# A change to a kernel

A Trainium2 kernel in raw Bass. Each change is traced through the code before it is run; then its result is given, and at the end why.

## The inputs

From the reference program:

~~~python
D_MODEL = 1024
BATCH = 1
SEQ = 256
DEPTH = 1
N_MEM = 256
D_MIX = D_MODEL
D_MLSTM = D_MIX // 2
N_MLSTM_HEADS = 4
MLSTM_HEAD_DIM = D_MLSTM // N_MLSTM_HEADS
MLSTM_CHUNK = 128
CONV_WIDTH = 5
D_GMLP = D_MIX - D_MLSTM
N_GMLP_GROUPS = 4
GMLP_GROUP_DIM = D_GMLP // N_GMLP_GROUPS
GMLP_CHUNK = 128
N_GATES = 4 * N_MLSTM_HEADS
PROJ_COLS = 4 * D_MLSTM + N_GATES + 2 * D_GMLP
N_XATTN_HEADS = 4
XATTN_HEAD_DIM = D_MODEL // N_XATTN_HEADS
N_EXPERT_GROUPS = 4
EXPERTS_PER_GROUP = 8
N_EXPERTS = N_EXPERT_GROUPS * EXPERTS_PER_GROUP
TOP_K_IN_GROUP = 2
D_EXPERT = D_MODEL // 2
MOE_BLOCK = 128
RMS_EPS = 1e-6
LN_EPS = 1e-5
NEG_INIT = -1e30
DEPTH_2 = 2
N_BRANCHES = 3
NORM_EPS = 1e-6
D_HYENA = 512
HYENA_EMB_DIM = 33
HYENA_FILTER_ORDER = 64
HYENA_FAST_DECAY_PCT = 0.3
HYENA_SLOW_DECAY_PCT = 1.5
HYENA_DECAY_TARGET = 1e-2
GLA_HEADS = 4
GLA_KEY_DIM = 512
GLA_VALUE_DIM = 512
GLA_HEAD_K = GLA_KEY_DIM // GLA_HEADS
GLA_HEAD_V = GLA_VALUE_DIM // GLA_HEADS
GLA_CHUNK = 64
def setup_inputs(seed=0):
    out = dict(first_inputs(seed))
    for name, value in second_inputs(seed + 1).items():
        if name != "x":
            out[name + "_2"] = value
    return out
def setup_inputs(seed=0):
    import zlib
    import numpy as np
    out = dict(_drawn_inputs(seed))
    spreads = {}
    factors = {'conv_b': 4.993, 'b_rg': 8.0, 'ln_v_b': 5.698}
    for name, (base, spread) in spreads.items():
        noise = np.random.default_rng([zlib.crc32(name.encode()), seed]).standard_normal(out[name].shape)
        drawn = base * np.exp(spread * noise) if base else spread * noise
        out[name] = jnp.asarray(drawn.astype(out[name].dtype))
    for name, factor in factors.items():
        out[name] = (out[name] * factor).astype(out[name].dtype)
    return out
~~~

## The kernel

This version passes the check below. Parts that the changes do not touch are left out, as marked.

~~~python
import concourse.bass as bass
from concourse import mybir
import contextlib
import numpy as np
F32 = mybir.dt.float32
F32R = mybir.dt.float32r
BF16 = mybir.dt.bfloat16
I32 = mybir.dt.int32
ALU = mybir.AluOpType
ACT = mybir.ActivationFunctionType
AX = mybir.AxisListType
T = 256
# ... lines 13 to 16 left out
U_MOE = 33
GROUPS = 16
UNITS_PER_GROUP = 12
U_B2 = U_MOE + GROUPS * UNITS_PER_GROUP
LAYER = [("v", 4), ("g", 4), ("pool", 4), ("qk0", 2), ("lr", 1), ("qk", 6), ("hy", 12), ("pb", 12), ("gb", 12),
         ("hb", 12), ("wo", 8), ("ffn", 66)]
L_AT, _n = {}, 0
for _name, _w in LAYER:
    L_AT[_name] = _n
    _n += _w
L_CHUNKS = _n
N_UNITS = U_B2 + (2 * L_CHUNKS + 1) // 2
PAR = {}
# ... lines 30 to 39 left out
N_PAR = _n
# ... lines 41 to 111 left out
    def up(self, *event):
        self.n += self.step
        if event:
            assert self.at.setdefault(event, self.n) == self.n, (self.sem.name, event)
        return self.sem, self.step
# ... lines 117 to 125 left out
    def wait_ge(self, sem, value):
        if self.met.get(sem.name, 0) < value:
            self.met[sem.name] = value
            if self.engine:
                self.engine.wait_ge(sem, value)
    def then_inc(self, sem, step):
        return self
# ... lines 133 to 136 left out
    def activation(self, *a, **k):
        return self.engine.activation(*a, **k) if self.engine else self
    def preload_act_table_set(self, name):
        return self.engine.preload_act_table_set(name) if self.engine else self
    def tensor_tensor(self, *a):
        return self.engine.tensor_tensor(*a) if self.engine else self
# ... lines 143 to 162 left out
    def dma_start(self, *a):
        return self.engine.dma_start(*a) if self.engine else self
# ... lines 165 to 182 left out
R = 7
# ... lines 184 to 187 left out
B2 = 2 * U_B2
MAGIC = 1.5 * 2.0 ** 23
C1, C2 = 6.28125, float(np.float32(2 * np.pi - 6.28125))
C3 = float(np.float32(2 * np.pi - 6.28125 - np.float64(np.float32(C2))))
PI_LO = float(np.nextafter(np.float32(np.pi), np.float32(0)))
# ... lines 193 to 199 stand in the diff
             "ewr": TABLES_FREE, "ek1": K1_FREE, "ez": U_B2, "ew0": U_B2 - 4, "ew1": U_B2, "ew2": U_B2}
FIRST_HOMES = {33: "ek1", 34: "egs", 35: "ez", 36: "ef2", 37: "ef1", 38: 5, 40: 6, 41: "eha", 42: "ela", 43: 0, 39: "ext",
               44: 1, 45: "ew0", 46: 2, 47: 3, 48: 4, 49: "ew1", 50: "ew2", 51: "ewr"}
def homes():
    home = {u: u % R for u in range(U_MOE)}
    home.update(FIRST_HOMES)
    follow, u = {}, max(FIRST_HOMES) + 1
    for v in range(U_MOE, U_B2):
        slot = home[v]
        if u < LAST_UNIT.get(slot, N_UNITS):
            home[u] = slot
            follow[v] = u
            u += 1
    assert u == U_B2 + R
    for u in range(u, N_UNITS):
        home[u] = home[u - R]
    return home, follow
# ... lines 217 to 228 left out
class Memory:
    def __init__(self, nc):
# ... lines 231 to 233 left out
        self.X = fix("X", [128, 2, 1024])
        HA_AT = fix.o
        self.HA = fix("HA", [128, 8, 256], F32R)
        LA_AT = fix.o
        self.LA = fix("LA", [128, 8, 256], F32R)
# ... lines 239 to 246 left out
        self.CONS = fix("CONS", [128, N_CON])
        self.SM = fix("SM", [128, 240])
# ... lines 249 to 254 left out
        self.P = [nc.alloc_psum_tensor(f"P{i}", [128, 512], F32) for i in range(8)]
# ... lines 256 to 259 left out
        self.IG = z("IG", [4, 2, 256])
        self.FG = z("FG", [4, 2, 256])
# ... lines 262 to 266 left out
        self.QP = z("QP", [128, 2, 260])
        self.QK = z("QK", [128, 8, 256])
        self.V1 = z("V1", [128, 2, 4, 130])
        self.SO = z("SO", [128, 2, 512])
        self.GV = z("GV", [128, 2, 512], keep=False)
        self.HS = z("HS", [128, 2, 512])
        self.GU = z("GU", [128, 4, 256])
# ... lines 274 to 278 left out
        self.MN = z("MN", [128, 2, 512])
        self.KW = z("KW", [128, 2, 2, 128])
# ... lines 281 to 286 stand in the diff
        K1_AT = ZEND - 8192
        WF_AT = Z + 34816
# ... lines 289 to 405 left out
        self.home, self.follow = homes()
# ... lines 407 to 412 left out
        self.bank = {}
        self.held = set()
        self.turn, self.misc = 0, 0
    def con(self, name, a=0, b=None, p=128):
        c = CON[name]
        return self.CONS[0:p, c + a:c + (CON_WIDTH.get(name, 128) if b is None else b)]
    def par(self, name, i=0, p=128, p0=0):
        return self.PARS[p0:p0 + p, PAR[name] + i:PAR[name] + i + 1]
# ... lines 421 to 433 left out
        self.bank[event] = b
# ... lines 435 to 445 left out
def spread(ap, *shape):
# ... lines 447 to 450 left out
class Signals:
    def __init__(self, nc):
        self.every = []
        def signal(name, step=1):
            self.every.append(Signal(nc, name, step))
            return self.every[-1]
        self.stream = signal("stream")
        self.unit = signal("unit")
        self.turned = signal("turned")
        self.turn = signal("turn")
        self.product = signal("product")
# ... lines 462 to 465 left out
        self.square = signal("square")
        self.root = signal("root")
        self.norm_hi = signal("norm_hi")
        self.act_hi = signal("act_hi")
        self.evac = signal("evac")
# ... lines 471 to 473 left out
        self.square_v = signal("square_v")
        self.mean = signal("mean")
        self.rstd = signal("rstd")
# ... lines 477 to 482 stand in the diff
        self.vec = signal("vec")
        self.conv = signal("conv")
# ... lines 485 to 493 left out
        self.landed = {name: signal(f"landed_{name}", 16) for name in (*range(R), *EXTRA)}
        self.x_in, self.x1_in, self.ident_in, self.par_in = (signal(n, 16) for n in ("x_in", "x1_in", "ident_in", "par_in"))
        self.mem0_in, self.mem1_in, self.con_in = (signal(n, 16) for n in ("mem0_in", "mem1_in", "con_in"))
# ... lines 497 to 501 left out
        self.first_in = signal("first_in", 16)
    def lo_of(self, c):
        return self.lo_p if c in LOW_ON_POOL else self.lo
    def counted(self):
# ... lines 506 to 519 stand in the diff
        slot = f"ew{(c - B2) // 2}"
        e.wait_ge(*s.unit[max(u for u in range(U_MOE, U_B2) if m.home[u] == slot)])
    e.activation(m.hi(c), m.raw(c), ACT.Copy).then_inc(*s.hi.up(c))
def hi_halves(e, m, s, first, end):
    for c in range(first, end):
        hi_half(e, m, s, c)
def lo_half(e, m, s, c):
    e.wait_ge(*s.hi[c])
    e.tensor_tensor(m.lo(c), m.raw(c), plain(m.hi(c)), ALU.subtract).then_inc(*s.lo_of(c).up(c))
def lo_halves(e, m, s, first, end):
    for c in range(first, end):
        if c not in LOW_ON_POOL:
            lo_half(e, m, s, c)
def square(e, m, s, x, column, scale, *event, width=512):
    n = s.square.n
    e.wait_ge(s.square.sem, n - 1)
    e.activation(m.JNK[:, n % 2 if n > 1 else 0, 0:width], x, ACT.Square, bias=0.0, scale=scale,
                 accum_out=column).then_inc(*s.square.up(*event))
def mean_square(e, m, s, tag, t, n):
    square(e, m, s, m.X[:, t, n * 512:(n + 1) * 512], m.SM[:, 200 + 2 * t + n:201 + 2 * t + n], (1.0 / D) ** 0.5, tag, t, n)
def rstd_columns(m, t, base):
    return (m.SM[:, base + 8 + 4 * t + i:base + 9 + 4 * t + i] for i in range(4))
def rstd_mean(e, m, s, tag, t, base=200):
    mean, y, a, r = rstd_columns(m, t, base)
    e.tensor_scalar(mean, m.SM[:, base + 2 * t:base + 1 + 2 * t], m.SM[:, base + 1 + 2 * t:base + 2 + 2 * t], EPS,
                    ALU.add, ALU.add).then_inc(*s.mean.up(tag, t))
# ... lines 546 to 557 left out
    e.activation(y, y, ACT.Exp, scale=-0.5).then_inc(*s.root.up(tag, t))
def rstd_root(e, m, s, tag, t, base=200):
    rstd_log(e, m, s, tag, t, base)
    rstd_exp(e, m, s, tag, t, base)
# ... lines 562 to 569 left out
def rstd_end(e, m, s, tag, t, base=200):
    rstd_step(e, m, s, tag, t, base)
    rstd_last(e, m, s, tag, t, base)
def rstd_diagonal(e, m, s, tag, t, before=None):
    mean, y, a, r = rstd_columns(m, t, 200)
    e.wait_ge(*s.rstd[tag, t])
    if before:
        sig, event = before
        e.wait_ge(*sig[event])
    e.tensor_scalar(m.DIAG[:, t, :], m.con("ident"), r, -0.5, ALU.mult, ALU.mult).then_inc(*s.diag.up(tag, t))
def norm_turn(e, m, s, tag, x, t):
    e.wait_ge(*s.diag[tag, t])
    for i in range(2):
        b = 4 + 2 * t + i
        for q in range(4):
            k = 4 * i + q
            for sig, event in m.free[b]:
                e.wait_ge(*sig[event])
            p = e.matmul(m.P[b][:, q * 128:(q + 1) * 128], x[:, t, k * 128:(k + 1) * 128], m.DIAG[:, t, :],
                         start=True, stop=True)
        p.then_inc(*s.turned.up(tag, t, i))
        m.free[b] = [(s.norm_lo, (tag, t, 4 * i + 3))]
def spread_root(e, m, s, tag, b):
    for t in range(2):
        e.wait_ge(*s.diag[tag, t])
        for sig, event in m.free[b]:
            e.wait_ge(*sig[event])
        e.matmul(m.P[b][:, t * 128:(t + 1) * 128], m.con("ones"), m.DIAG[:, t, :], start=True,
                 stop=True).then_inc(*s.product.up("spread", tag, t))
    m.bank["spread", tag] = b
    m.free[b] = [(s.evac, ("spread", tag))]
def root_rows(e, m, s, tag):
    e.wait_ge(*s.product["spread", tag, 1])
    e.activation(m.RB[:, :], m.P[m.bank["spread", tag]][:, 0:256], ACT.Copy).then_inc(*s.evac.up("spread", tag))
def norm_hi(e, m, s, tag, hi, gain, t, i):
    e.wait_ge(*s.turned[tag, t, i])
    for q in range(4):
        k = 4 * i + q
        e.activation(hi[:, k, t * 128:(t + 1) * 128], m.P[4 + 2 * t + i][:, q * 128:(q + 1) * 128], ACT.Copy,
                     scale=m.par(gain, k)).then_inc(*s.norm_hi.up(tag, t, k))
def norm_lo(e, m, s, tag, hi, lo, gain, t, i):
    ta = slice(t * 128, (t + 1) * 128)
    e.wait_ge(*s.norm_hi[tag, t, 4 * i + 3])
    for q in range(4):
        k = 4 * i + q
        e.scalar_tensor_tensor(lo[:, k, ta], m.P[4 + 2 * t + i][:, q * 128:(q + 1) * 128], m.par(gain, k),
                               plain(hi[:, k, ta]), ALU.mult, ALU.subtract).then_inc(*s.norm_lo.up(tag, t, k))
def normed(s, tag, hi, lo):
    return Operand(hi, lo, lambda k, t: (s.norm_hi, (tag, t, k)), lambda k, t: (s.norm_lo, (tag, t, k)))
def stream_t(e, m, s, c, a, freed, kt=8, parts=1):
    hi, lo = m.hi(c), m.lo(c)
    b = m.next_bank(c)
    e.wait_ge(*s.hi[c])
    for q in range(parts):
        out = m.P[b][:, q * 256:(q + 1) * 256]
        for k in range(kt):
            w = slice((q * kt + k) * 128, (q * kt + k + 1) * 128)
            for t in range(2):
                sig, event = a.hi_mark(k, t)
                e.wait_ge(*sig[event])
            for sig, event in m.free[b]:
                e.wait_ge(*sig[event])
            e.matmul(out, hi[:, w], a.hi[:, k, :], start=k == 0, stop=False)
            e.wait_ge(*s.lo_of(c)[c])
            e.matmul(out, lo[:, w], a.hi[:, k, :], start=False, stop=False)
            for t in range(2):
                sig, event = a.lo_mark(k, t)
                e.wait_ge(*sig[event])
            p = e.matmul(out, hi[:, w], a.lo[:, k, :], start=False, stop=k == kt - 1)
    p.then_inc(*s.stream.up(c))
    m.free[b] = [freed]
# ... lines 641 to 694 left out
def stream_tile(e, m, s, c0, j, t, a, freed, pairs=(0, 1, 2, 3)):
    if j == 0:
        m.next_bank((c0, t))
    b = m.bank[c0, t]
    p = rows_part(e, m, s, c0 + j, j, t, b, a, pairs)
    if t == 1:
        p.then_inc(*s.stream.up(c0 + j))
    elif j == 3:
        p.then_inc(*s.stream.up("t0", c0 + j))
    if j == 3:
        m.free[b] = [freed]
QK_CHUNK = (5, 7, 9, 11, 13, 15, 17, 19)
# ... lines 707 to 709 left out
    return slice(t * 128, t * 128 + 128) if d == 0 else slice(t * 128 + 127, (t * 128 - 1) if t else None, -1)
def at_end(ap, d, t):
    i = t * 128 + (127 if d == 0 else 0)
# ... lines 713 to 719 stand in the diff
    fetch(e, m, s, A, 1)
    fetch(e, m, s, A, 2)
# ... lines 722 to 728 stand in the diff
    e.dma_start(m.LNB[:, :], A["ln_b"].partition_broadcast(128)).then_inc(*s.ln_b_in.up(0))
    e.wait_ge(*s.cleared_p["BS"])
# ... lines 731 to 735 left out
def gpsimd_start(e, m, s):
    e.memset(m.QP[:, :, :], 0.0).then_inc(*s.cleared_p.up("QP"))
    e.memset(m.V1[:, :, :, 128:130], 1.0).then_inc(*s.cleared_p.up("V1"))
# ... lines 739 to 746 stand in the diff
        e.wait_ge(*s.vec["centred", t])
        e.wait_ge(*s.ln_g_in[0])
        e.tensor_tensor(v, v, m.LNG[:, :], ALU.mult).then_inc(*s.gained.up("mult", t))
        e.wait_ge(*s.ln_b_in[0])
# ... lines 751 to 781 stand in the diff
    e.wait_ge(*s.func["row scales"])
    for sig, event in m.free[7]:
# ... lines 784 to 788 left out
    p.then_inc(*s.turn.up("columns"))
    m.free[7] = [(s.drain, ("columns",))]
# ... lines 791 to 797 stand in the diff
    tensor_numerators(e, m, s, 0)
    stream_t(e, m, s, 30, mem, (s.evac, ("kx", 5)))
# ... lines 800 to 803 left out
    vx = lambda h, j: stream_rows(e, m, s, range(31 + 4 * h, 35 + 4 * h), j, mem, lambda t: (s.evac, ("vx", h, t)))
# ... lines 805 to 827 left out
    for t in range(2):
        for j in range(4):
            if (t, j) == (1, 3):
                raw_turn(e, m, s, "xattn", 0, [(s.drain, ("mixed", 0, n)) for n in range(2)])
                raw_turn(e, m, s, "xattn", 1, [(s.drain, ("mixed", 1, 0))] * 2, (0,))
            stream_tile(e, m, s, 43, j, t, y, (s.drain, ("mixed", t, 1)), pairs=WO_PAIRS)
def tensor_scores(e, m, s, h):
# ... lines 835 to 851 left out
    p.then_inc(*s.product.up("gate rows", h))
# ... lines 853 to 894 left out
def tensor_spatial(e, m, s, half):
# ... lines 896 to 899 left out
    for g in (2 * half, 2 * half + 1):
        for c in range(2):
            out = m.P[b][:, (g % 2) * 256 + c * 128:(g % 2) * 256 + c * 128 + 128]
            e.wait_ge(*s.gained[c])
            e.matmul(out, m.GV[:, c, g * 128:(g + 1) * 128], m.WST[:, g, :], start=True, stop=False)
            e.wait_ge(*s.b_s_in[0])
            p = e.matmul(out, m.con("ones"), m.BS[:, g, :], start=False, stop=True)
    p.then_inc(*s.product.up("spatial", half))
    m.free[b] = [(s.drain, ("gmlp", 2 * half + 1))]
def scalar_mixer(e, m, s):
    e.preload_act_table_set("natural_log_exp_and_others")
    e.wait_ge(*s.vec["SM"])
# ... lines 912 to 935 stand in the diff
    scalar_conv_in(e, m, s, 0)
    e.wait_ge(*s.square_v[1])
    for t, landed in enumerate((s.mem0_in, s.mem1_in)):
        for n in range(2):
# ... lines 940 to 961 stand in the diff
    scalar_conv_in(e, m, s, 4)
# ... lines 963 to 968 stand in the diff
    e.activation(rt, rt, ACT.Ln, bias=1.0).then_inc(*s.func.up("log f"))
    hi_half(e, m, s, 18)
    scalar_keys_x(e, m, s, 0)
# ... lines 972 to 977 stand in the diff
    e.wait_ge(*s.vec["nc"])
    for d in range(2):
# ... lines 980 to 985 stand in the diff
    scalar_keys_x(e, m, s, 2)
# ... lines 987 to 992 stand in the diff
    scalar_silu(e, m, s, 0)
    scalar_silu(e, m, s, 4)
    hi_half(e, m, s, 26)
    scalar_silu(e, m, s, 2)
    scalar_silu(e, m, s, 6)
    hi_half(e, m, s, 27)
    e.preload_act_table_set("sigmoid_and_others")
    e.wait_ge(*s.evac["o", 1])
    e.activation(m.SO[:, :, :], m.SO[:, :, :], ACT.Sigmoid).then_inc(*s.func.up("so"))
# ... lines 1002 to 1014 stand in the diff
    hi_half(e, m, s, 33)
    scalar_keys_x(e, m, s, 4)
    scalar_weights(e, m, s, 1)
    scalar_state(e, m, s, 0)
    hi_half(e, m, s, 34)
# ... lines 1020 to 1025 left out
    hi_half(e, m, s, 35)
    scalar_state(e, m, s, 1)
    hi_half(e, m, s, 36)
# ... lines 1029 to 1031 left out
    hi_half(e, m, s, 37)
# ... lines 1033 to 1040 left out
    hi_half(e, m, s, 40)
# ... lines 1042 to 1045 left out
    hi_half(e, m, s, 41)
    scalar_values_x(e, m, s, 1)
    hi_halves(e, m, s, 42, 45)
    scalar_heads(e, m, s, 1)
    hi_half(e, m, s, 45)
# ... lines 1051 to 1053 left out
    hi_halves(e, m, s, 46, 49)
    e.wait_ge(*s.drain["mixed", 0, 1])
    mean_square(e, m, s, "xattn", 0, 1)
    hi_halves(e, m, s, 49, 52)
    e.wait_ge(*s.stream["t0", 46])
    norm_hi(e, m, s, "raw xattn", m.HA, "g_xattn", 0, 0)
# ... lines 1060 to 1067 stand in the diff
    e.wait_ge(*s.cleared_p["QP"])
# ... lines 1069 to 1075 stand in the diff
    e.activation(m.KT[:, i, :], m.P[m.bank[KX_CHUNK[i]]][:, 0:256], ACT.Copy).then_inc(*s.evac.up("kx", i))
def scalar_values_x(e, m, s, h):
    for t in range(2):
        e.wait_ge(*s.stream[34 + 4 * h if t else ("t0", 34 + 4 * h)])
        e.activation(m.VN[:, t, h * 512:(h + 1) * 512], m.P[m.bank[31 + 4 * h, t]][:, :],
                     ACT.Copy).then_inc(*s.evac.up("vx", h, t))
def scalar_silu(e, m, s, i):
    e.wait_ge(*s.conv[i + 1])
    e.activation(m.QK[:, i:i + 2, :], m.QK[:, i:i + 2, :], ACT.Silu).then_inc(*s.func.up("silu", i))
# ... lines 1085 to 1089 left out
    e.activation(y, y, ACT.Exp, scale=-0.5).then_inc(*s.func.up("root", *tag))
# ... lines 1091 to 1093 left out
def scalar_state(e, m, s, h):
# ... lines 1095 to 1097 left out
    e.activation(m.CA[:, h % 2, :, 0:129], m.P[m.bank["caug", h]][:, 0:260].rearrange("p (d c) -> p d c", d=2)[:, :, 0:129],
                 ACT.Copy, scale=SC).then_inc(*s.evac.up("caug", h))
# ... lines 1100 to 1109 left out
def scalar_head_square(e, m, s, h):
    e.wait_ge(*s.drain["out", h])
    for t in range(2):
        square(e, m, s, m.HS[:, t, h * 128:(h + 1) * 128], m.SM[:, 4 + h * 2 + t:5 + h * 2 + t], 1.0, "head", h, t, width=128)
def scalar_heads(e, m, s, p):
    e.wait_ge(*s.turn["heads", p])
    e.wait_ge(*s.stream[28])
    for q in (2 * p, 2 * p + 1):
        e.activation(m.HA[:, q, :], m.P[m.bank["heads", p]][:, (q % 2) * 256:(q % 2) * 256 + 256], ACT.Copy,
                     scale=m.par("g_head", q)).then_inc(*s.act_hi.up("y", q))
def scalar_gated(e, m, s, half):
    e.wait_ge(*s.stream[28])
    for g in (2 * half, 2 * half + 1):
        e.wait_ge(*s.drain["gmlp", g])
        e.activation(m.HA[:, 4 + g, :], m.GU[:, g, :], ACT.Copy).then_inc(*s.act_hi.up("y", 4 + g))
def vector_mixer(e, m, s):
    e.memset(m.SM[:, :], 0.0).then_inc(*s.vec.up("SM"))
# ... lines 1127 to 1154 stand in the diff
    for t in range(2):
# ... lines 1156 to 1162 stand in the diff
    vector_conv(e, m, s, 2)
    norm_lo(e, m, s, "mem", m.HB, m.LB, "g_mem", 0, 0)
    lo_half(e, m, s, 14)
    norm_lo(e, m, s, "mem", m.HB, m.LB, "g_mem", 0, 1)
    lo_half(e, m, s, 15)
    vector_conv(e, m, s, 3)
    norm_lo(e, m, s, "mem", m.HB, m.LB, "g_mem", 1, 0)
    lo_half(e, m, s, 16)
    norm_lo(e, m, s, "mem", m.HB, m.LB, "g_mem", 1, 1)
    lo_half(e, m, s, 17)
    vector_conv(e, m, s, 4)
    e.wait_ge(*s.func["log f"])
    e.scalar_tensor_tensor(m.FG[:, :, :], m.FG[:, :, :], 0.0, m.RT1[:, :, :], ALU.min, ALU.subtract).then_inc(*s.vec.up("lf"))
    lo_half(e, m, s, 18)
# ... lines 1177 to 1186 left out
    e.tensor_tensor(m.IG[:, :, :], m.IG[:, :, :], m.RT1[:, :, :], ALU.subtract).then_inc(*s.vec.up("u"))
    e.wait_ge(*s.vec["u"])
    for d in range(2):
        o = order(d, d)
        e.tensor_tensor_scan(m.FG[:, d, o], m.IG[:, d, o], m.IG[:, d, o], -3e38, ALU.max, ALU.max).then_inc(*s.vec.up("max", d))
    for d in range(2):
        e.wait_ge(*s.vec["max", d])
        e.tensor_tensor(m.SM[0:4, 16 + d:17 + d], at_end(m.FG, d, d), at_end(m.RT1, d, d), ALU.add).then_inc(*s.vec.up("carry", d))
# ... lines 1195 to 1202 left out
    e.tensor_scalar(m.NC[0:4, :, :], m.FG[:, :, :], -1.0, None, ALU.mult).then_inc(*s.vec.up("nc"))
    e.tensor_tensor(m.RT1[:, :, :], m.RT1[:, :, :], m.FG[:, :, :], ALU.add).then_inc(*s.vec.up("bc"))
# ... lines 1205 to 1212 left out
    for t in range(2):
        stats = m.SM[:, 32 + 6 * t:38 + 6 * t]
        e.wait_ge(*s.evac["gv", t])
        e.bn_stats(stats, m.GV[:, t, :]).then_inc(*s.vec.up("stats", t))
# ... lines 1217 to 1259 left out
def vector_square(e, m, s, t):
    e.tensor_tensor_reduce(m.JNK[:, 1, :], m.X[:, t, 512:1024], m.X[:, t, 512:1024], 1.0 / D, 0.0, ALU.mult, ALU.add,
                           m.SM[:, 201 + 2 * t:202 + 2 * t]).then_inc(*s.square_v.up(t))
def vector_norm_root(e, m, s, tag, t, before):
    e.wait_ge(*s.square[tag, t, 1])
# ... lines 1265 to 1270 left out
def vector_conv(e, m, s, i):
    out = m.QK[:, i, :]
    e.wait_ge(*s.evac["qk", i])
# ... lines 1274 to 1288 left out
def vector_weights(e, m, s, h):
    r = h % 2
    e.wait_ge(*s.product["gate rows", h])
# ... lines 1292 to 1330 left out
def vector_head_norm(e, m, s, p):
    ss = m.SM[:, 4 + 4 * p:8 + 4 * p]
    e.wait_ge(*s.square["head", 2 * p + 1, 1])
# ... lines 1334 to 1343 left out
def vector_heads(e, m, s, p):
    e.wait_ge(*s.act_hi["y", 2 * p + 1])
    for q in (2 * p, 2 * p + 1):
        e.scalar_tensor_tensor(m.LA[:, q, :], m.P[m.bank["heads", p]][:, (q % 2) * 256:(q % 2) * 256 + 256],
                               m.par("g_head", q), plain(m.HA[:, q, :]), ALU.mult, ALU.subtract).then_inc(*s.act_lo.up("y", q))
def vector_gated(e, m, s, half):
    e.wait_ge(*s.product["spatial", half])
    for g in (2 * half, 2 * half + 1):
        e.wait_ge(*s.evac["gu", g])
# ... lines 1353 to 1362 left out
def sync_attend(e, m, s, A):
    e.wait_ge(*s.stream[46])
    e.wait_ge(*s.norm_lo["raw xattn", 0, 7])
    e.wait_ge(*s.gained[1])
    e.wait_ge(*s.norm_hi["raw xattn", 0, 7])
# ... lines 1368 to 1396 left out
def tensor_attend(e, m, s):
    mem = normed(s, "mem", m.HB, m.LB)
    a = normed(s, "raw xattn", m.HA, m.LA)
    stream_t(e, m, s, 47, mem, (s.evac, ("kx", 6)))
    raw_turn(e, m, s, "xattn", 1, [(s.drain, ("mixed", 1, 1))] * 2, (1,))
    stream_t(e, m, s, 48, mem, (s.evac, ("kx", 7)))
    b = m.next_bank("bias")
    e.wait_ge(*s.vec["bias diagonal"])
    for sig, event in m.free[b]:
        e.wait_ge(*sig[event])
    e.matmul(m.P[b][:, 0:40], m.con("ones", p=40), m.BRD[:, :], start=True, stop=True).then_inc(*s.product.up("bias"))
    m.free[b] = [(s.drain, ("bias",))]
# ... lines 1409 to 1427 left out
    for t in range(2):
        for j in range(4):
# ... lines 1430 to 1433 left out
            stream_tile(e, m, s, 61, j, t, att, (s.drain, ("attended", t, 1)))
# ... lines 1435 to 1446 left out
def tensor_att_turn(e, m, s, h):
# ... lines 1448 to 1455 left out
    m.free[6] = [(s.drain, ("att turned", h))]
def tensor_att_out(e, m, s, h):
    e.wait_ge(*s.drain["att turned", h])
# ... lines 1459 to 1467 left out
def scalar_attend(e, m, s):
# ... lines 1469 to 1494 left out
    e.activation(m.WRH[:, :, :], m.WR[:, :, :], ACT.Copy).then_inc(*s.func.up("wrh"))
    e.activation(m.LTB[:, :], m.con("lt"), ACT.Copy).then_inc(*s.func.up("ltb"))
    e.activation(m.ONB[:, :], m.con("ones"), ACT.Copy).then_inc(*s.func.up("onb"))
# ... lines 1498 to 1512 left out
def scalar_queries_x(e, m, s, i):
# ... lines 1514 to 1516 left out
    e.activation(m.QX[:, i % 4, :], m.P[m.bank[49 + i]][:, 0:256], ACT.Copy).then_inc(*s.evac.up("qx", i))
# ... lines 1518 to 1526 left out
def scalar_att_out(e, m, s, h):
    e.wait_ge(*s.product["att out", h])
    e.wait_ge(*s.stream[48])
    for k in range(2):
        e.activation(m.HB[:, 2 * h + k, :], m.P[7][:, k * 256:(k + 1) * 256], ACT.Copy).then_inc(*s.act_hi.up("att", 2 * h + k))
def vector_attend(e, m, s):
# ... lines 1533 to 1535 left out
    e.tensor_scalar(m.BRD[:, :], m.con("ident", 0, 40, p=40), m.par("br", p=40), None,
                    ALU.mult).then_inc(*s.vec.up("bias diagonal"))
# ... lines 1538 to 1540 left out
    e.wait_ge(*s.product["bias"])
    e.tensor_copy(m.BRB[:, :], m.P[m.bank["bias"]][:, 0:40]).then_inc(*s.drain.up("bias"))
    for t in range(2):
        e.wait_ge(*s.square["xattn", t, 1])
# ... lines 1545 to 1574 left out
    e.wait_ge(*s.square["moe", 0, 1])
# ... lines 1576 to 1581 left out
def vector_scale(e, m, s, tag, t):
    mean, y, a, r = rstd_columns(m, t, 200)
    e.wait_ge(*s.rstd[tag, t])
    e.tensor_scalar(m.SM[:, 12 + t:13 + t], r, -0.5, None, ALU.mult).then_inc(*s.scale.up(tag, t))
# ... lines 1586 to 1590 left out
def vector_att_softmax(e, m, s, h):
# ... lines 1592 to 1594 left out
    e.tensor_reduce(sm[:, 0:2], m.P[b][:, :].rearrange("p (t m) -> p t m", t=2), AX.X, ALU.max).then_inc(*s.vec.up("att top", h))
# ... lines 1596 to 1604 left out
def vector_att_turn(e, m, s, h):
# ... lines 1606 to 1608 left out
    e.tensor_copy(m.PTX[:, :, :], m.P[6][:, :].rearrange("p (m t) -> p m t", m=2)).then_inc(*s.drain.up("att turned", h))
# ... lines 1610 to 1680 left out
def scalar_route_lower(e, m, s):
    for i in range(2):
# ... lines 1683 to 1685 left out
        e.activation(m.RXH[:, 2 * i:2 * i + 2, :], m.P[4 + i][:, :].rearrange("p (k t) -> p k t", k=2),
                     ACT.Copy).then_inc(*s.act_hi.up("route", i))
def scalar_route_upper(e, m, s, t, i):
    e.wait_ge(*s.turn["route", t, i])
    e.activation(m.RUH[:, 2 * i:2 * i + 2, t * 128:(t + 1) * 128],
                 m.P[6 - 2 * t + i][:, 0:256].rearrange("p (k t) -> p k t", k=2), ACT.Copy).then_inc(*s.act_hi.up("route", 2 + i, t))
def scalar_route(e, m, s):
# ... lines 1693 to 1697 left out
    for t in range(2):
        if t:
            e.wait_ge(*s.product["logits"])
            e.activation(m.LGT[:, :], m.P[m.bank["logits"]][0:40, 0:256], ACT.Copy).then_inc(*s.evac.up("logits"))
        e.wait_ge(*s.scale["moe", t])
        e.activation(m.NHI[:, t, :], m.X[:, t, :], ACT.Copy, scale=m.SM[:, 12 + t:13 + t]).then_inc(*s.norm_hi.up("moe", t))
# ... lines 1704 to 1730 left out
def max_of(e, s, a, top, tag):
    e.tensor_reduce(top, a, AX.X, ALU.max).then_inc(*s.vec.up("top", tag))
def not_max(e, s, a, top, rest, tag):
    e.wait_ge(*s.vec["top", tag])
    e.tensor_tensor(rest, a, spread(top, *a.shape), ALU.not_equal).then_inc(*s.vec.up("rest", tag))
# ... lines 1736 to 1740 left out
def first_of(e, s, rest, index, tag):
    e.wait_ge(*s.vec["numbered", tag])
    e.tensor_reduce(index, rest, AX.X, ALU.min).then_inc(*s.vec.up("first", tag))
def one_hot(e, m, s, rest, index, hot, tag):
# ... lines 1745 to 1747 left out
    e.tensor_tensor(hot, io, spread(index, *shape), ALU.is_equal).then_inc(*s.vec.up("hot", tag))
# ... lines 1749 to 1752 left out
def vector_route(e, m, s):
    e.wait_ge(*s.square["moe", 1, 1])
# ... lines 1755 to 1759 left out
    e.wait_ge(*s.drain["bias"])
# ... lines 1761 to 1781 left out
    e.tensor_tensor(tmg, m.LG[:, :, 0:8], spread(gm, 128, 2, 8), ALU.subtract).then_inc(*s.vec.up("group gaps"))
# ... lines 1783 to 1785 left out
    e.tensor_tensor(g4(ONE), spread(ohg, *all4), oh1, ALU.mult).then_inc(*s.vec.up("one"))
# ... lines 1787 to 1795 left out
    e.tensor_tensor(g4(TWO), spread(ohg, *all4), g4(OH2), ALU.mult).then_inc(*s.vec.up("two"))
# ... lines 1797 to 1803 left out
def vector_norm_rest(e, m, s, t):
    e.wait_ge(*s.norm_hi["moe", t])
    e.scalar_tensor_tensor(m.NLO[:, t, :], m.X[:, t, :], m.SM[:, 12 + t:13 + t], plain(m.NHI[:, t, :]), ALU.mult,
                           ALU.subtract).then_inc(*s.norm_lo.up("moe", t))
def vector_route_weights(e, m, s):
# ... lines 1809 to 1816 left out
    e.tensor_reduce(qd, tm, AX.X, ALU.add).then_inc(*s.vec.up("expert gap"))
    e.wait_ge(*s.func["group exp"])
    e.tensor_reduce(pt, tmg, AX.X, ALU.add).then_inc(*s.vec.up("group sum"))
# ... lines 1820 to 1958 left out
def tensor_products(e, m, s, g, which, kp):
    G, r, u = g // 2, (g // 2) % 2, first_unit(g) + 4 * which + kp
    w = m.slot[m.home[u]]
    e.wait_ge(*s.landed[m.home[u]][u])
# ... lines 1963 to 1974 left out
def tensor_down(e, m, s, g, k):
    u = first_unit(g) + 8 + k
    w = m.slot[m.home[u]]
    e.wait_ge(*s.landed[m.home[u]][u])
# ... lines 1979 to 1994 left out
def tensor_combine_part(e, m, s, g, t, n, bank=None):
# ... lines 1996 to 2007 left out
def tensor_part_turn(e, m, s, i):
# ... lines 2009 to 2017 left out
    p.then_inc(*s.turned.up("x part", i))
def tensor_last_turned(e, m, s, n):
# ... lines 2020 to 2029 left out
    p.then_inc(*s.turned.up("raw mix0", n))
def tensor_filter(e, m, s, l, i):
# ... lines 2032 to 2054 left out
    if 22 <= i < 26:
        kind, h = (i - 22) // 2, i % 2
# ... lines 2057 to 2064 left out
        p.then_inc(*s.product.up("filter", l, kind, h))
# ... lines 2066 to 2074 left out
def scalar_experts(e, m, s, A):
    e.preload_act_table_set("silu_and_others")
    for g in range(GROUPS):
# ... lines 2078 to 2092 left out
        e.activation(m.HT[:, :, :], m.P[m.bank["hidden", g]][:, :].rearrange("p (k s) -> p k s", k=4),
                     ACT.Copy).then_inc(*s.evac.up("hidden", g))
# ... lines 2095 to 2128 left out
def scalar_filter(e, m, s, l, i):
# ... lines 2130 to 2133 left out
    if 22 <= i < 26:
        kind, h = (i - 22) // 2, i % 2
# ... lines 2136 to 2279 left out
            e.tensor_tensor(m.HF[0:1, 0, 0, :], m.HF[0:1, 0, 0, :], m.HBI[:, l, :], ALU.add).then_inc(*s.vec.up("bias", l))
# ... lines 2281 to 2427 left out
def raw_turn(e, m, s, tag, t, marks, halves=(0, 1)):
    for i in halves:
        b = 4 + 2 * t + i
        sig, event = marks[i]
        e.wait_ge(*sig[event])
        for sig, event in m.free[b]:
            e.wait_ge(*sig[event])
        for q in range(4):
            k = 4 * i + q
            p = e.transpose(m.P[b][:, q * 128:(q + 1) * 128], m.X[:, t, k * 128:(k + 1) * 128], m.con("ident"))
        p.then_inc(*s.turned.up("raw " + tag, t, i))
        m.free[b] = [(s.norm_lo, ("raw " + tag, t, 4 * i + 3))]
# ... lines 2440 to 2455 left out
def tensor_layer(e, m, s, l):
    mix, ffn = f"mix{l}", f"ffn{l}"
    chunk = lambda name, i=0: chunk_of(l, name, i)
    raw = normed(s, "raw " + mix, m.HA, m.LA) if l else raw_x(m, s)
# ... lines 2460 to 2511 left out
    def gate(which, h, j):
# ... lines 2513 to 2557 left out
    raw = normed(s, "raw " + ffn, m.HA, m.LA)
# ... lines 2559 to 2566 left out
            stream_tile(e, m, s, chunk("ffn"), j, t, raw, (s.evac, ("bn", l, t)))
# ... lines 2568 to 2682 left out
    for kind in range(2):
# ... lines 2684 to 2766 left out
    mix, ffn = f"mix{l}", f"ffn{l}"
    chunk = lambda name, i=0: chunk_of(l, name, i)
    before = (l - 1, 1)
# ... lines 2770 to 2832 left out
        e.activation(v, v, ACT.Exp, scale=-1.0).then_inc(*s.func.up("exp decay", l, t))
        e.wait_ge(*s.func["exp decay", l, t])
        e.activation(v, v, ACT.Ln, bias=1.0).then_inc(*s.func.up("log decay", l, t))
# ... lines 2836 to 2882 left out
    for kind in range(2):
# ... lines 2884 to 2988 left out
    before = {"pb": None, "gb": "pb", "hb": "gb"}[which]
# ... lines 2990 to 3010 left out
def gpsimd_layer(e, m, s, l):
# ... lines 3012 to 3023 left out
    for g in range(4):
# ... lines 3025 to 3035 left out
        ws = pool_window(m, g)
# ... lines 3037 to 3090 left out
        rstd_mean(e, m, s, tag, t, base=224)
    vector_post(e, m, s, l, w, t, 1, bank)
    rstd_end(e, m, s, tag, t, base=224)
# ... lines 3094 to 3104 left out
    mix, ffn = f"mix{l}", f"ffn{l}"
# ... lines 3106 to 3392 left out
        product = m.P[m.bank[chunks[0], t]][:, :]
# ... lines 3394 to 3406 left out
    for kind, x in enumerate((m.XC, m.XSN)):
# ... lines 3408 to 3494 left out
def host_arrays(I):
    ws = np.zeros((N_UNITS, 128, 2048), np.float32)
# ... lines 3497 to 3509 left out
    gates = np.zeros((1024, 128), np.float32)
    for i, kind in enumerate((0, 2, 1, 3)):
# ... lines 3512 to 3558 left out
        up, dn = I["ffn_w_up_2"][l], kt(I["ffn_w_down_2"][l])
# ... lines 3560 to 3578 left out
    par = np.zeros((128, N_PAR), np.float32)
# ... lines 3580 to 3584 left out
    for i, kind in enumerate((0, 2, 1, 3)):
# ... lines 3586 to 3588 left out
    for l in range(2):
# ... lines 3590 to 3593 left out
        for i, n in enumerate(("b1", "freq1", "b2", "freq2")):
            par[:, PAR[f"hf{l}"] + i] = np.tile(I[f"hy_filt_{n}_2"][l], 2)
# ... lines 3596 to 3631 left out
~~~

## The check

Each version is built for the chip and then run in the instruction-level simulator with its race detector on. The run must end, and the outputs must be finite and agree with the reference within bounds. A version can fail by a data race, a semaphore race, a deadlock, NaN or inf, wrong values, a read of memory that it has not written, or a refusal by the build. The simulator fills memory that was never written with NaN and refuses most reads of bytes that still belong to an earlier tile. The race detector takes semaphore waits and drains, with what follows from them, as order. Queue order serves between TensorE's matmuls and transposes, except in the row-tile case below; on another engine it does not order a compute instruction's write after an earlier compute instruction's read, whatever the distance. It also counts as data races, when nothing orders them, two engines on one PSUM bank and 32-partition quadrant, reads included; two matmuls from different row tiles of one tiling mode into one bank and quadrant; and two Pool instructions in which different Q7 cores both read or both write the same 16 partitions, the cores being counted from each operand's start partition. A wait on an engine's compute instruction covers its earlier compute instructions. Most reads of SBUF or PSUM bytes last written under another tensor's name are refused, padding included.

## Change 1, to the kernel above

~~~diff
--- before.py
+++ after.py
@@ -193,7 +193,7 @@
 SC = 128 ** -0.5
 XS = 256 ** -0.5
 CON_WIDTH = {"iota": 64, "onehot": 512, "cf": 130, "cb": 130, "m2": 64, "edge": 64, "lrone": 1}
-LOW_ON_POOL = {1, 3} | {B2 + l * L_CHUNKS + L_AT["ffn"] + 12 for l in range(2)}
+LOW_ON_POOL = {B2 + l * L_CHUNKS + L_AT["ffn"] + 12 for l in range(2)}
 EXTRA = ("ek1", "egs", "ez", "ef2", "ef1", "ext", "eha", "ela", "ew0", "ew1", "ew2", "ewr")
 ONCE, TABLES_FREE, K1_FREE = U_MOE + 12, U_MOE + 5 * UNITS_PER_GROUP, U_MOE + 12 * UNITS_PER_GROUP
 LAST_UNIT = {"egs": ONCE, "ext": ONCE, "ef1": TABLES_FREE, "ef2": TABLES_FREE, "eha": TABLES_FREE, "ela": TABLES_FREE,
@@ -281,6 +281,7 @@
         self.CA = z("CA", [128, 2, 2, 130])
         self.T1 = z("T1", [128, 2, 130])
         self.DN = z("DN", [128, 4])
+        self.RB0 = z("RB0", [128, 256])
         self.QX = at("QX", [128, 4, 256], Z + 16384)
         self.PX = at("PX", [128, 2, 2, 256], Z + 28672)
         self.PTX = at("PTX", [128, 2, 256], Z + 32768)
@@ -477,6 +478,7 @@
         self.diag = signal("diag")
         self.scale = signal("scale")
         self.scaled = signal("scaled")
+        self.scaled_p = signal("scaled_p")
         self.norm_lo = signal("norm_lo")
         self.act_lo = signal("act_lo")
         self.drain = signal("drain")
@@ -506,14 +508,14 @@
         for sig in self.every:
             sig.known, sig.total, sig.n = True, sig.n, 0
 def fetch(e, m, s, A, u):
-    if u == U_B2:
+    if u in (0, U_B2):
         w = m.slot[m.home[u]]
-        e.dma_start(w[:, 0:1024], A["ws"][u][:, 0:1024]).then_inc(*s.first_in.up(0))
+        e.dma_start(w[:, 0:1024], A["ws"][u][:, 0:1024]).then_inc(*s.first_in.up(u))
         e.dma_start(w[:, 1024:2048], A["ws"][u][:, 1024:2048]).then_inc(*s.landed[m.home[u]].up(u))
         return
     e.dma_start(m.slot[m.home[u]], A["ws"][u]).then_inc(*s.landed[m.home[u]].up(u))
 def hi_half(e, m, s, c):
-    e.wait_ge(*(s.first_in[0] if c == B2 else s.landed[m.home[c // 2]][c // 2]))
+    e.wait_ge(*(s.first_in[c // 2] if c in (0, B2) else s.landed[m.home[c // 2]][c // 2]))
     if c >= B2 + NH or NH <= c < B2:
         e.wait_ge(*s.stream[c - NH])
     elif c >= B2:
@@ -713,7 +715,7 @@
     return ap[:, d, i:i + 1]
 def sync_start(e, m, s, A):
     e.dma_start(m.X[:, 0, :], A["x"][0]).then_inc(*s.x_in.up(0))
-    e.dma_start(m.CONS[:, 0:128], A["con"][:, 0:128]).then_inc(*s.ident_in.up(0))
+    e.dma_start(m.CONS[:, 0:256], A["con"][:, 0:256]).then_inc(*s.ident_in.up(0))
     e.dma_start(m.PARS[:, :], A["par"]).then_inc(*s.par_in.up(0))
     fetch(e, m, s, A, 0)
     e.dma_start(m.X[:, 1, :], A["x"][1]).then_inc(*s.x1_in.up(0))
@@ -722,7 +724,7 @@
     e.dma_start(m.MEM[:, 0, :], A["mem"][0]).then_inc(*s.mem0_in.up(0))
     e.dma_start(m.MEM[:, 1, :], A["mem"][1]).then_inc(*s.mem1_in.up(0))
     fetch(e, m, s, A, 3)
-    e.dma_start(m.CONS[:, 128:], A["con"][:, 128:]).then_inc(*s.con_in.up(0))
+    e.dma_start(m.CONS[:, 256:], A["con"][:, 256:]).then_inc(*s.con_in.up(0))
     for u in range(4, R):
         fetch(e, m, s, A, u)
     e.dma_start(m.LNG[:, :], A["ln_g"].partition_broadcast(128)).then_inc(*s.ln_g_in.up(0))
@@ -739,8 +741,14 @@
     e.memset(m.ONEROW[:, :], 1.0).then_inc(*s.cleared_p.up("ONEROW"))
     e.memset(m.BS[:, :, :], 0.0).then_inc(*s.cleared_p.up("BS"))
     e.memset(m.NC[:, :, :], 0.0).then_inc(*s.cleared_p.up("NC"))
-    lo_half(e, m, s, 1)
-    lo_half(e, m, s, 3)
+    for i in range(8):
+        q = m.QP[:, i % 2, 2:258]
+        e.wait_ge(*s.evac["qp", i])
+        e.wait_ge(*s.evac["spread", "mix"])
+        e.tensor_tensor(q, q, m.RB0[:, :], ALU.mult).then_inc(*s.scaled_p.up("qk", i))
+    for i in range(4):
+        e.wait_ge(*s.evac["gu in", i])
+        e.tensor_tensor(m.GU[:, i, :], m.GU[:, i, :], m.RB0[:, :], ALU.mult).then_inc(*s.scaled_p.up("gu", i))
 def gpsimd_mixer(e, m, s):
     for t in range(2):
         v = m.GV[:, t, :]
@@ -751,31 +759,37 @@
         e.wait_ge(*s.gained["mult", t])
         e.tensor_tensor(v, v, m.LNB[:, :], ALU.add).then_inc(*s.gained.up(t))
 def tensor_mixer(e, m, s):
-    a = normed(s, "mix", m.HA, m.LA)
-    norm_turn(e, m, s, "mix", m.X, 0)
-    for j in range(3):
-        stream_tile(e, m, s, 0, j, 0, a, None)
-    norm_turn(e, m, s, "mix", m.X, 1)
-    stream_tile(e, m, s, 0, 3, 0, a, (s.evac, ("v", 0)))
-    for j in range(4):
-        stream_tile(e, m, s, 0, j, 1, a, (s.evac, ("v", 1)))
-    stream_t(e, m, s, 4, a, (s.evac, ("gate", 3)))
+    a = normed(s, "raw mix", m.HA, m.LA)
+    v = lambda j, t: stream_tile(e, m, s, 0, j, t, a, (s.evac, ("v", t)))
+    e.wait_ge(*s.ident_in[0])
+    raw_turn(e, m, s, "mix", 0, [(s.x_in, (0,))] * 2)
+    v(0, 0)
+    raw_turn(e, m, s, "mix", 1, [(s.x1_in, (0,))] * 2)
+    v(1, 0)
+    v(0, 1)
+    v(1, 1)
+    v(2, 0)
+    v(2, 1)
+    v(3, 0)
+    v(3, 1)
+    stream_t(e, m, s, 4, a, (s.scaled, ("gates",)))
+    spread_root(e, m, s, "mix", 4)
     e.wait_ge(*s.con_in[0])
     o_freed = lambda t: (s.evac, ("o", t))
     o_chunks = (6, 8, 10, 12)
-    stream_t(e, m, s, 5, a, (s.evac, ("qk", 0)))
+    stream_t(e, m, s, 5, a, (s.evac, ("qp", 0)))
     stream_rows(e, m, s, o_chunks, 0, a, o_freed)
-    stream_t(e, m, s, 7, a, (s.evac, ("qk", 1)))
+    stream_t(e, m, s, 7, a, (s.evac, ("qp", 1)))
     stream_rows(e, m, s, o_chunks, 1, a, o_freed)
     norm_turn(e, m, s, "mem", m.MEM, 0)
-    stream_t(e, m, s, 9, a, (s.evac, ("qk", 2)))
+    stream_t(e, m, s, 9, a, (s.evac, ("qp", 2)))
     norm_turn(e, m, s, "mem", m.MEM, 1)
     stream_rows(e, m, s, o_chunks, 2, a, o_freed)
-    stream_t(e, m, s, 11, a, (s.evac, ("qk", 3)))
+    stream_t(e, m, s, 11, a, (s.evac, ("qp", 3)))
     stream_rows(e, m, s, o_chunks, 3, a, o_freed)
     mem = normed(s, "mem", m.HB, m.LB)
     for i in range(4):
-        stream_t(e, m, s, QK_CHUNK[4 + i], a, (s.evac, ("qk", 4 + i)))
+        stream_t(e, m, s, QK_CHUNK[4 + i], a, (s.evac, ("qp", 4 + i)))
         stream_t(e, m, s, KX_CHUNK[i], mem, (s.evac, ("kx", i)))
     ident4 = m.CONS[0:4, 0:4]
     src = [(m.IG, 0, 0), (m.IG, 0, 1), (m.IG, 1, 0), (m.IG, 1, 1), (m.RT1, 0, 0), (m.RT1, 0, 1), (m.RT1, 1, 1), (m.RT1, 1, 0)]
@@ -791,7 +805,7 @@
     for j in range(4):
         stream_rows(e, m, s, (21, 22, 23, 24), j, a, lambda t: (s.evac, ("gv", t)))
     for i in range(4):
-        stream_t(e, m, s, 25 + i, a, (s.evac, ("gu", i)))
+        stream_t(e, m, s, 25 + i, a, (s.evac, ("gu in", i)))
     tensor_scores(e, m, s, 0)
     stream_t(e, m, s, 29, mem, (s.evac, ("kx", 4)))
     tensor_scores(e, m, s, 1)
@@ -912,24 +926,27 @@
     e.wait_ge(*s.x_in[0])
     mean_square(e, m, s, "mix", 0, 0)
     e.wait_ge(*s.par_in[0])
-    rstd_root(e, m, s, "mix", 0)
-    hi_half(e, m, s, 0)
-    norm_hi(e, m, s, "mix", m.HA, "g_mix", 0, 0)
+    norm_hi(e, m, s, "raw mix", m.HA, "g_mix", 0, 0)
+    hi_halves(e, m, s, 0, 2)
+    norm_hi(e, m, s, "raw mix", m.HA, "g_mix", 0, 1)
+    norm_hi(e, m, s, "raw mix", m.HA, "g_mix", 1, 0)
+    hi_half(e, m, s, 2)
+    norm_hi(e, m, s, "raw mix", m.HA, "g_mix", 1, 1)
+    hi_half(e, m, s, 3)
     e.wait_ge(*s.x1_in[0])
     mean_square(e, m, s, "mix", 1, 0)
-    hi_half(e, m, s, 1)
-    norm_hi(e, m, s, "mix", m.HA, "g_mix", 0, 1)
-    hi_halves(e, m, s, 2, 4)
+    hi_halves(e, m, s, 4, 6)
+    rstd_root(e, m, s, "mix", 0)
     rstd_root(e, m, s, "mix", 1)
-    hi_halves(e, m, s, 4, 6)
-    norm_hi(e, m, s, "mix", m.HA, "g_mix", 1, 0)
-    norm_hi(e, m, s, "mix", m.HA, "g_mix", 1, 1)
+    hi_half(e, m, s, 6)
     scalar_values(e, m, s, 0)
-    hi_halves(e, m, s, 6, 9)
+    hi_halves(e, m, s, 7, 9)
     scalar_values(e, m, s, 1)
-    e.wait_ge(*s.stream[4])
+    e.wait_ge(*s.product["spread", "mix", 1])
+    e.activation(m.RB0[:, :], m.P[m.bank["spread", "mix"]][:, 0:256], ACT.Copy).then_inc(*s.evac.up("spread", "mix"))
+    e.wait_ge(*s.scaled["gates"])
     for kind in range(4):
-        e.activation((m.IG if kind < 2 else m.FG)[:, kind % 2, :], m.P[m.bank[4]][32 * kind:32 * kind + 4, 0:256],
+        e.activation((m.IG if kind < 2 else m.FG)[:, kind % 2, :], m.GU[32 * kind:32 * kind + 4, 0, :],
                      ACT.Identity, bias=m.par("gate_b", p=4, p0=32 * kind), scale=1.0).then_inc(*s.evac.up("gate", kind))
     e.wait_ge(*s.con_in[0])
     hi_half(e, m, s, 9)
@@ -940,22 +957,27 @@
             e.wait_ge(*landed[0])
             square(e, m, s, m.MEM[:, t, n * 512:(n + 1) * 512], m.SM[:, 200 + 2 * t + n:201 + 2 * t + n],
                    (1.0 / D) ** 0.5, "mem", t, n)
+    scalar_conv_first(e, m, s, 0)
     hi_half(e, m, s, 10)
     rstd_root(e, m, s, "mem", 0)
     rstd_root(e, m, s, "mem", 1)
     hi_half(e, m, s, 11)
     scalar_conv_in(e, m, s, 1)
-    hi_halves(e, m, s, 12, 14)
+    hi_half(e, m, s, 12)
+    scalar_conv_first(e, m, s, 1)
+    hi_half(e, m, s, 13)
     scalar_conv_in(e, m, s, 2)
     norm_hi(e, m, s, "mem", m.HB, "g_mem", 0, 0)
+    scalar_conv_first(e, m, s, 2)
     hi_half(e, m, s, 14)
     norm_hi(e, m, s, "mem", m.HB, "g_mem", 0, 1)
     hi_half(e, m, s, 15)
     scalar_conv_in(e, m, s, 3)
     norm_hi(e, m, s, "mem", m.HB, "g_mem", 1, 0)
+    scalar_conv_first(e, m, s, 3)
     for t in range(2):
         e.wait_ge(*s.stream[12 if t else ("t0", 12)])
-        e.activation(m.SO[:, t, :], m.P[m.bank[6, t]][:, :], ACT.Copy).then_inc(*s.evac.up("o", t))
+        e.activation(m.SO[:, t, :], m.P[m.bank[6, t]][:, :], ACT.Copy, scale=m.SM[:, 12 + t:13 + t]).then_inc(*s.evac.up("o", t))
     hi_half(e, m, s, 16)
     norm_hi(e, m, s, "mem", m.HB, "g_mem", 1, 1)
     hi_half(e, m, s, 17)
@@ -963,6 +985,7 @@
     rt = m.RT1[:, :, :]
     e.wait_ge(*s.evac["gate", 3])
     e.activation(rt, m.FG[:, :, :], ACT.Abs).then_inc(*s.func.up("abs f"))
+    scalar_conv_first(e, m, s, 4)
     e.wait_ge(*s.func["abs f"])
     e.activation(rt, rt, ACT.Exp, scale=-1.0).then_inc(*s.func.up("exp f"))
     e.wait_ge(*s.func["exp f"])
@@ -972,6 +995,7 @@
     hi_half(e, m, s, 19)
     scalar_conv_in(e, m, s, 5)
     hi_half(e, m, s, 20)
+    scalar_conv_first(e, m, s, 5)
     scalar_keys_x(e, m, s, 1)
     hi_half(e, m, s, 21)
     scalar_conv_in(e, m, s, 6)
@@ -980,6 +1004,7 @@
         ta, tb = slice(d * 128, d * 128 + 128), slice((1 - d) * 128, (1 - d) * 128 + 128)
         e.activation(m.KWR[:, d, :], m.IG[:, d, ta], ACT.Exp, bias=at_end(m.NC[0:4, :, :], d, d)).then_inc(*s.func.up("kwr", d))
         e.activation(m.SI[:, d, :], m.NC[0:4, d, tb], ACT.Exp, bias=m.SM[0:4, 16 + d:17 + d]).then_inc(*s.func.up("si", d))
+    scalar_conv_first(e, m, s, 6)
     e.wait_ge(*s.vec["bc"])
     e.activation(rt, rt, ACT.Exp, scale=-1.0).then_inc(*s.func.up("row scales"))
     hi_half(e, m, s, 22)
@@ -987,6 +1012,7 @@
     hi_half(e, m, s, 23)
     scalar_conv_in(e, m, s, 7)
     hi_half(e, m, s, 24)
+    scalar_conv_first(e, m, s, 7)
     scalar_keys_x(e, m, s, 3)
     hi_half(e, m, s, 25)
     e.preload_act_table_set("silu_and_others")
@@ -1002,13 +1028,18 @@
     e.preload_act_table_set("gelu_apprx_tanh_and_others")
     for t in range(2):
         e.wait_ge(*s.stream[24 if t else ("t0", 24)])
-        e.activation(m.GV[:, t, :], m.P[m.bank[21, t]][:, :], ACT.Gelu_apprx_tanh).then_inc(*s.evac.up("gv", t))
+        e.activation(m.GV[:, t, :], m.P[m.bank[21, t]][:, :], ACT.Gelu_apprx_tanh,
+                     scale=m.SM[:, 12 + t:13 + t]).then_inc(*s.evac.up("gv", t))
     hi_halves(e, m, s, 28, 30)
-    for i in range(4):
+    for i in range(5):
+        if i < 4:
+            e.wait_ge(*s.stream[25 + i])
+            e.activation(m.GU[:, i, :], m.P[m.bank[25 + i]][:, 0:256], ACT.Copy).then_inc(*s.evac.up("gu in", i))
+        if i < 3:
+            hi_half(e, m, s, 30 + i)
         if i:
-            hi_half(e, m, s, 29 + i)
-        e.wait_ge(*s.stream[25 + i])
-        e.activation(m.GU[:, i, :], m.P[m.bank[25 + i]][:, 0:256], ACT.Gelu_apprx_tanh).then_inc(*s.evac.up("gu", i))
+            e.wait_ge(*s.scaled_p["gu", i - 1])
+            e.activation(m.GU[:, i - 1, :], m.GU[:, i - 1, :], ACT.Gelu_apprx_tanh).then_inc(*s.evac.up("gu", i - 1))
     e.preload_act_table_set("natural_log_exp_and_others")
     scalar_rstd(e, m, s, 2, "ln")
     scalar_weights(e, m, s, 0)
@@ -1060,8 +1091,9 @@
     norm_hi(e, m, s, "raw xattn", m.HA, "g_xattn", 0, 1)
 def scalar_values(e, m, s, t):
     e.wait_ge(*s.stream[3 if t else ("t0", 3)])
+    e.wait_ge(*s.scale["mix", t])
     e.activation(m.V1[:, t, :, 0:128], m.P[m.bank[0, t]][:, :].rearrange("p (h d) -> p h d", h=4),
-                 ACT.Copy).then_inc(*s.evac.up("v", t))
+                 ACT.Copy, scale=m.SM[:, 12 + t:13 + t]).then_inc(*s.evac.up("v", t))
 def scalar_conv_in(e, m, s, i):
     bank = m.P[m.bank[QK_CHUNK[i]]]
     e.wait_ge(*s.stream[QK_CHUNK[i]])
@@ -1069,7 +1101,9 @@
     if i > 1:
         e.wait_ge(*s.conv[i - 2])
     e.activation(m.QP[:, i % 2, 2:258], bank[:, 0:256], ACT.Copy).then_inc(*s.evac.up("qp", i))
-    e.activation(m.QK[:, i, :], bank[:, 0:256], ACT.Identity, bias=m.par("conv_b", i),
+def scalar_conv_first(e, m, s, i):
+    e.wait_ge(*s.scaled_p["qk", i])
+    e.activation(m.QK[:, i, :], m.QP[:, i % 2, 2:258], ACT.Identity, bias=m.par("conv_b", i),
                  scale=m.par("conv_w", 16 + i)).then_inc(*s.evac.up("qk", i))
 def scalar_keys_x(e, m, s, i):
     e.wait_ge(*s.stream[KX_CHUNK[i]])
@@ -1127,28 +1161,31 @@
     e.wait_ge(*s.vec["SM"])
     e.wait_ge(*s.x_in[0])
     vector_square(e, m, s, 0)
-    e.wait_ge(*s.ident_in[0])
-    e.wait_ge(*s.square["mix", 0, 0])
-    e.wait_ge(*s.square_v[0])
-    rstd_mean(e, m, s, "mix", 0)
-    rstd_end(e, m, s, "mix", 0)
-    rstd_diagonal(e, m, s, "mix", 0)
     e.wait_ge(*s.par_in[0])
-    lo_half(e, m, s, 0)
-    norm_lo(e, m, s, "mix", m.HA, m.LA, "g_mix", 0, 0)
+    norm_lo(e, m, s, "raw mix", m.HA, m.LA, "g_mix", 0, 0)
+    lo_halves(e, m, s, 0, 2)
+    norm_lo(e, m, s, "raw mix", m.HA, m.LA, "g_mix", 0, 1)
+    norm_lo(e, m, s, "raw mix", m.HA, m.LA, "g_mix", 1, 0)
+    lo_half(e, m, s, 2)
+    norm_lo(e, m, s, "raw mix", m.HA, m.LA, "g_mix", 1, 1)
+    lo_half(e, m, s, 3)
     e.wait_ge(*s.x1_in[0])
     vector_square(e, m, s, 1)
-    norm_lo(e, m, s, "mix", m.HA, m.LA, "g_mix", 0, 1)
-    lo_half(e, m, s, 2)
     e.wait_ge(*s.square["mix", 1, 0])
-    e.wait_ge(*s.square_v[1])
-    rstd_mean(e, m, s, "mix", 1)
-    rstd_end(e, m, s, "mix", 1)
-    rstd_diagonal(e, m, s, "mix", 1)
-    lo_halves(e, m, s, 4, 6)
-    norm_lo(e, m, s, "mix", m.HA, m.LA, "g_mix", 1, 0)
-    norm_lo(e, m, s, "mix", m.HA, m.LA, "g_mix", 1, 1)
-    lo_halves(e, m, s, 6, 10)
+    for t in range(2):
+        e.wait_ge(*s.square_v[t])
+        rstd_mean(e, m, s, "mix", t)
+    lo_half(e, m, s, 4)
+    e.wait_ge(*s.ident_in[0])
+    for t in range(2):
+        rstd_end(e, m, s, "mix", t)
+        vector_scale(e, m, s, "mix", t)
+        rstd_diagonal(e, m, s, "mix", t)
+    lo_halves(e, m, s, 5, 9)
+    e.wait_ge(*s.stream[4])
+    e.wait_ge(*s.evac["spread", "mix"])
+    e.tensor_tensor(m.GU[:, 0, :], m.P[m.bank[4]][:, 0:256], m.RB0[:, :], ALU.mult).then_inc(*s.scaled.up("gates"))
+    lo_half(e, m, s, 9)
     e.wait_ge(*s.con_in[0])
     vector_conv(e, m, s, 0)
     lo_half(e, m, s, 10)
@@ -1156,7 +1193,7 @@
         e.wait_ge(*s.square["mem", t, 1])
         rstd_mean(e, m, s, "mem", t)
         rstd_end(e, m, s, "mem", t)
-        rstd_diagonal(e, m, s, "mem", t, (s.turned, ("mix", t, 1)))
+        rstd_diagonal(e, m, s, "mem", t, (s.product, ("spread", "mix", t)))
     lo_half(e, m, s, 11)
     vector_conv(e, m, s, 1)
     lo_halves(e, m, s, 12, 14)
~~~

### Trace

1. The hunks, in order.
   - `LOW_ON_POOL` loses chunks 1 and 3.
   - `RB0` [128,256] is added to Z, and the signal `scaled_p` is added.
   - `fetch` splits unit 0, and `hi_half` uses `first_in[c // 2]`.
   - The `CONS` split moves from column 128 to 256.
   - Pool gets eight QP multiplies and four GU multiplies.
   - TensorE transposes raw X in banks 4 to 7, interleaves the v tiles and adds `spread_root` in bank 4. The freeing events become `qp`, `gu in` and `gates`.
   - ScalarE reorders the start, writes RB0, reads gates from GU, splits `scalar_conv_first` from `scalar_conv_in`, scales o, gv and v by SM columns 12 and 13, and runs GU in two stages.
   - VectorE reorders norms and roots, adds `vector_scale`, multiplies the gates into `GU[:, 0, :]`, and changes the mem diagonal's guard.

2. Low halves. VectorE runs 0,1 / 2 / 3 / 4 / 5..8 / 9, then 10 on. Each of chunks 0 to 9 is made once on `s.lo`, and `lo_of` now picks `lo` for 1 and 3.

3. First fetch. `first_in` goes to 16 for event 0 and 32 for `U_B2`. `B2 // 2` is `U_B2`, so both keys exist. Chunk 0 reads columns 0:1024 behind `first_in`; chunk 1 waits for `landed`. Can the second DMA meet the first wait? It fills a slot reused much later, so it cannot be in flight at that wait.

4. Start-up cycle? TensorE waits for x and ident and transposes t=0 into banks 4 and 5. ScalarE does `norm_hi` (0,0), hi 0, hi 1, `norm_hi` (0,1). VectorE does `norm_lo` (0,0), lo 0, lo 1, `norm_lo` (0,1). Then `v(0, 0)` runs, `raw_turn` t=1 follows, and only then do both engines need `turned["raw mix", 1, 0]`. Middle trip: `v(2, 0)` needs hi 2 and lo 2, which stand after `norm_hi`/`norm_lo` (1,0). Last trip: `v(3, 1)` needs hi 3 and lo 3. No cycle. The tags "raw mix" agree among turn, hi, lo and `normed`.

5. JNK overwrites, since the root waits between squares are gone. ScalarE squares 0 and 1 both use `JNK[:, 0]`, with a wait of only n-1 = 0 at n = 1. Is the second write ordered? `norm_hi` (1,0) waits for the second transpose, issued after `v(0, 0)`, which waited for `norm_hi` (0,k), instructions later than square 0. That covers it. VectorE's two writes of `JNK[:, 1]` are joined likewise: `norm_lo` (1,0) waits for `norm_hi` (1,0), behind `v(0, 0)`, behind `norm_lo` (0,k). The mem squares keep `square_v[1]`.

6. Roots. `square["mix", 1, 0]` covers square (0,0) on the same engine. ScalarE reaches both roots after hi 4 and 5; VectorE has issued both means before lo 4, which needs only hi 4. `rstd_end`, `vector_scale` and the diagonal follow. `scalar_values` waits for `scale["mix", t]`. Columns 12 and 13 carry r·-0.5, the same factor as the diagonal. Head sums reach only column 11, carries sit at 16 and 17; uses in omitted lines are not printed.

7. Row scales. `spread_root` waits for both diagonals and for bank 4's last `norm_lo`. `ones.T @ DIAG` puts token t's root in column t on every partition. `con("ones")` needs to be in columns 128:256 to be covered by `ident_in`; the CON layout is omitted, and the new split fits that layout. The mem diagonals wait for `product["spread", "mix", t]`, closing the overwrite of DIAG. `norm_turn` for mem waits for `evac["spread", "mix"]` on bank 4. RB0 is written under its own name before either reader passes that same event.

8. Gates. VectorE waits for `stream[4]` and the RB0 event, and takes one PSUM and one SBUF input, which the Trainium skill's PSUM page allows. ScalarE is past values 0 and 1 when it writes RB0, with no wait on VectorE beyond diagonals and scales. The gate reads start at partitions 0, 32, 64, 96 of GU, all written by the 128-row product. Later `gu in` 0 overwrites GU[0]: ScalarE has waited for `evac["gate", 3]` before `abs f`, so its own reads are complete.

9. QP. For i = 0: `qp` 0, Pool multiply after `evac["qp", 0]`, then `conv_first` after `scaled_p["qk", 0]`, then `vector_conv` after `evac["qk", 0]`. For i = 2 the buffer is reused after `conv[0]`, which follows all of those. For i = 7 it waits for `conv[5]`. Columns 0, 1, 258, 259 stay zero. Pool operands are SBUF on all 128 partitions, so cores match, and no PSUM is touched.

10. Does anything between `conv_in` and `conv_first` need VectorE past that conv? i = 0: only mem squares. i = 1: hi 12. i = 2: `norm_hi` mem (0,0), whose diagonal precedes conv 1. i = 3: `norm_hi` (1,0), same. i = 4: `abs f`, needing `gate` 3. i = 5: hi 20. i = 7: hi 24. i = 6 is the sensitive one: `e.wait_ge(*s.vec["nc"])` now stands before `conv_first` 6. A `vector_conv` 6 ahead of `nc` would deadlock. VectorE lines 1195 to 1202 before it and 1205 to 1212 after it are omitted; the printed lines show no such order.

11. GU. ScalarE loop: i=0 copies 0 and does hi 30; i=1 copies 1, hi 31, Gelu 0 after `scaled_p`; i=4 only Gelu 3. Chunks 30 to 32 are each done once. Pool's GU work precedes `gained`; nothing TensorE does through chunk 28 in the printed lines needs `gained`, so no cycle. `vector_gated` still waits for `evac["gu", g]`.

12. Values. v, o and gv have tokens on partitions and take column scales; qk, gates and gu have tokens along the free axis and take RB0. All consumers of raw HA/LA get one root. The conv bias is added after the multiply, and both Gelus see scaled input.

13. Space: RB0 adds 1024 bytes per partition to Z; the limit is in omitted lines, so no total can be formed.

14. Forecast: every printed access closes. The riskiest new access is ScalarE's read of QP in `scalar_conv_first`, closed by `e.wait_ge(*s.scaled_p["qk", i])`. Residual risk is the unseen place of conv 6 against `nc`, then the unseen CON and Z layouts. A pass is expected.

Verdict before the run: it passes the check (chance of passing: 75 in 100).

### Result

The version passed the check. It also gave the right result on a Trainium2 chip.

## Why change 1 passed

A near version deadlocked:

~~~text
DeadlockException: Deadlock detected!
simulate(): machine quiescent with 58 timeline(s) still parked — deadlock:
  core 0 I-1240: parked on SemWait { wait: SyncWait { sync_type: semaphore, id: 122, ant_name: Some("scaled"), wait_mode: sem_ge_imm, wait_value: Some(1), wait_reg: None }, receive_overhead_ns: 8 }
  core 0 I-229: parked on SemWait { wait: SyncWait { sync_type: semaphore, id: 100, ant_name: Some("stream"), wait_mode: sem_ge_imm, wait_value: Some(9), wait_reg: None }, receive_overhead_ns: 0 }
[cut]
~~~

From that version to this one:

~~~diff
--- before.py
+++ after.py
@@ -1182,8 +1182,9 @@
         vector_scale(e, m, s, "mix", t)
         rstd_diagonal(e, m, s, "mix", t)
-    lo_halves(e, m, s, 5, 10)
+    lo_halves(e, m, s, 5, 9)
     e.wait_ge(*s.stream[4])
     e.wait_ge(*s.evac["spread", "mix"])
     e.tensor_tensor(m.GU[:, 0, :], m.P[m.bank[4]][:, 0:256], m.RB0[:, :], ALU.mult).then_inc(*s.scaled.up("gates"))
+    lo_half(e, m, s, 9)
     e.wait_ge(*s.con_in[0])
     vector_conv(e, m, s, 0)
~~~

The gates block is where the two versions differ. VectorE now produces `scaled["gates"]` with `e.tensor_tensor(m.GU[:, 0, :], ...)`. ScalarE runs `e.wait_ge(*s.scaled["gates"])`, then the four gate activations, and only then `hi_half(e, m, s, 9)`. `lo_half` begins with `e.wait_ge(*s.hi[c])`, so VectorE's low half 9 can finish only after that ScalarE wait.

The passing version keeps `lo_halves(e, m, s, 5, 9)` before the multiply and `lo_half(e, m, s, 9)` after it. High halves 5 to 8 come before the RB0 write and the gates wait on ScalarE, so the multiply can be reached.

The near version ran `lo_halves(e, m, s, 5, 10)` first. VectorE waited for high half 9, while ScalarE waited for `scaled` to reach 1. The message shows I-1240 parked on `scaled`, value 1, which fits the gates event as the first use of that signal. It does not name the other half of the pair in the printed part. I-229, parked on `stream` value 9, is likely downstream.

The rule comes from the code: engines wait in program order, and two crossed waits never end. The near version on a chip: not run.

The trace in hindsight. The deciding ordering was listed in step 2 ("5..8 / 9") but never tested: step 4 closed cycles only for chunks 0 to 3, and no step set high half 9 against `scaled["gates"]`.

Step 8 is false in "with no wait on VectorE beyond diagonals and scales". The spread product is issued after `stream_t` of chunk 4, which also waits for low half 4 and the raw `norm_lo` marks, and values 1 needs chunks that use low halves 0 to 3.

Step 10 left conv 6 against `nc` open on left-out lines, and steps 7 and 13 left the CON layout and Z space open. The pass settles these for the check, and the chip's right result agrees.

To carry over. When an evacuation on one engine is made to wait for a new product of another, check that nothing queued before that product needs work the first engine issues after its new wait, here the low half of chunk 9.
